# Winograd 2x2 block products for part of the conv projections, with attention and conv outputs staged through DRAM and PSUM pools re-partitioned

A Trainium2 kernel in Tile, reviewed for correctness before it was run.

## The reference

~~~python
import jax, jax.numpy as jnp
from jax import lax
import numpy as np
D_MODEL = 4096
BATCH = 1
SEQ = 256
DEPTH = 1
MIX_WIDTH = D_MODEL
CONV_WIDTH = MIX_WIDTH // 2
ATTN_WIDTH = MIX_WIDTH - CONV_WIDTH
HEAD_DIM = 128
N_Q_HEADS = ATTN_WIDTH // HEAD_DIM
N_KV_HEADS = max(1, N_Q_HEADS // 4)
GQA_GROUP = N_Q_HEADS // N_KV_HEADS
KV_WIDTH = N_KV_HEADS * HEAD_DIM
WINDOW = 128
BLOCK = 128
DN_ALPHA = (2.0 * DEPTH) ** 0.25
DN_BETA = (8.0 * DEPTH) ** -0.25
LN_EPS = 1e-5
NEG_INF = -1e30
OFF_CB = 0
OFF_CC = OFF_CB + CONV_WIDTH
OFF_CH = OFF_CC + CONV_WIDTH
OFF_CZ = OFF_CH + CONV_WIDTH
OFF_Q = OFF_CZ + CONV_WIDTH
OFF_K = OFF_Q + ATTN_WIDTH
OFF_V = OFF_K + KV_WIDTH
OFF_AZ = OFF_V + KV_WIDTH
PROJ_WIDTH = OFF_AZ + ATTN_WIDTH
kernel_name = "hybrid_shortconv_swa_deepnorm_encoder"
def layer_norm(x, g, b):
    xf = x.astype(jnp.float32)
    mu = jnp.mean(xf, axis=-1, keepdims=True)
    var = jnp.mean(jnp.square(xf - mu), axis=-1, keepdims=True)
    y = (xf - mu) * lax.rsqrt(var + LN_EPS) * g.astype(jnp.float32) + b.astype(jnp.float32)
    return y.astype(x.dtype)
def alibi_slopes(n_heads):
    h = jnp.arange(1, n_heads + 1, dtype=jnp.float32)
    return jnp.exp2(-8.0 * h / n_heads)
def centred_short_conv(u, w):
    up = jnp.pad(u, ((0, 0), (1, 1), (0, 0)))
    return up[:, :-2] * w[0] + up[:, 1:-1] * w[1] + up[:, 2:] * w[2]
def banded_window_attention(q, k, v, sink):
    b, s, _ = q.shape
    nb = s // BLOCK
    qb = q.reshape(b, nb, BLOCK, N_KV_HEADS, GQA_GROUP, HEAD_DIM).astype(jnp.float32)
    def band(t):
        t = t.reshape(b, nb, BLOCK, N_KV_HEADS, HEAD_DIM).astype(jnp.float32)
        tp = jnp.pad(t, ((0, 0), (1, 1), (0, 0), (0, 0), (0, 0)))
        return jnp.concatenate([tp[:, :-2], tp[:, 1:-1], tp[:, 2:]], axis=2)
    kb, vb = band(k), band(v)
    scores = jnp.einsum("bnqhgd,bnkhd->bnhgqk", qb, kb) * (HEAD_DIM ** -0.5)
    blk = jnp.arange(nb, dtype=jnp.int32)[:, None]
    q_pos = blk * BLOCK + jnp.arange(BLOCK, dtype=jnp.int32)[None, :]
    k_pos = (blk - 1) * BLOCK + jnp.arange(3 * BLOCK, dtype=jnp.int32)[None, :]
    dist = jnp.abs(q_pos[:, :, None] - k_pos[:, None, :])
    valid = (dist <= WINDOW) & (k_pos[:, None, :] >= 0) & (k_pos[:, None, :] < s)
    slopes = alibi_slopes(N_Q_HEADS).reshape(N_KV_HEADS, GQA_GROUP)
    bias = -slopes[None, None, :, :, None, None] * dist[None, :, None, None].astype(jnp.float32)
    scores = jnp.where(valid[None, :, None, None], scores + bias, NEG_INF)
    sink_l = sink.astype(jnp.float32).reshape(1, 1, N_KV_HEADS, GQA_GROUP, 1, 1)
    m = jnp.maximum(jnp.max(scores, axis=-1, keepdims=True), sink_l)
    p = jnp.exp(scores - m)
    denom = jnp.sum(p, axis=-1, keepdims=True) + jnp.exp(sink_l - m)
    out = jnp.einsum("bnhgqk,bnkhd->bnqhgd", p / denom, vb)
    return out.reshape(b, s, ATTN_WIDTH).astype(q.dtype)
def hybrid_layer(x, w_in, conv_w, sink, w_out, ln_g, ln_b):
    p = x @ w_in
    c_b = p[..., OFF_CB:OFF_CC]
    c_c = p[..., OFF_CC:OFF_CH]
    c_h = p[..., OFF_CH:OFF_CZ]
    c_z = p[..., OFF_CZ:OFF_Q]
    a_q = p[..., OFF_Q:OFF_K]
    a_k = p[..., OFF_K:OFF_V]
    a_v = p[..., OFF_V:OFF_AZ]
    a_z = p[..., OFF_AZ:PROJ_WIDTH]
    y_conv = c_b * centred_short_conv(c_c * c_h, conv_w) * jax.nn.silu(c_z)
    y_attn = banded_window_attention(a_q, a_k, a_v, sink) * jax.nn.silu(a_z)
    y = jnp.concatenate([y_conv, y_attn], axis=-1) @ w_out
    return layer_norm(DN_ALPHA * x + y, ln_g, ln_b)
def setup_inputs(seed: int = 0) -> dict:
    key = jax.random.key(seed)
    ks = jax.random.split(key, 10)
    x = jax.random.normal(ks[0], (BATCH, SEQ, D_MODEL), jnp.float32)
    emb_ln_g = 1.0 + 0.02 * jax.random.normal(ks[1], (D_MODEL,), jnp.float32)
    emb_ln_b = 0.02 * jax.random.normal(ks[2], (D_MODEL,), jnp.float32)
    col_scale = (jnp.ones((PROJ_WIDTH,), jnp.float32)
                 .at[OFF_CH:OFF_CZ].set(DN_BETA)
                 .at[OFF_V:OFF_AZ].set(DN_BETA))
    w_in = (jax.random.normal(ks[3], (DEPTH, D_MODEL, PROJ_WIDTH), jnp.float32)
            * (D_MODEL ** -0.5) * col_scale)
    conv_w = jax.random.normal(ks[4], (DEPTH, 3, CONV_WIDTH), jnp.float32) * (3.0 ** -0.5)
    sink = 0.5 * jax.random.normal(ks[5], (DEPTH, N_Q_HEADS), jnp.float32)
    w_out = (jax.random.normal(ks[6], (DEPTH, MIX_WIDTH, D_MODEL), jnp.float32)
             * (MIX_WIDTH ** -0.5) * DN_BETA)
    ln_g = 1.0 + 0.02 * jax.random.normal(ks[7], (DEPTH, D_MODEL), jnp.float32)
    ln_b = 0.02 * jax.random.normal(ks[8], (DEPTH, D_MODEL), jnp.float32)
    return {"x": x, "emb_ln_g": emb_ln_g, "emb_ln_b": emb_ln_b, "w_in": w_in,
            "conv_w": conv_w, "sink": sink, "w_out": w_out, "ln_g": ln_g, "ln_b": ln_b}
def reference(x, emb_ln_g, emb_ln_b, w_in, conv_w, sink, w_out, ln_g, ln_b):
    h = layer_norm(x, emb_ln_g, emb_ln_b)
    for l in range(DEPTH):
        h = hybrid_layer(h, w_in[l], conv_w[l], sink[l], w_out[l], ln_g[l], ln_b[l])
    return h
_drawn_inputs = setup_inputs
def setup_inputs(seed=0):
    import zlib
    import numpy as np
    out = dict(_drawn_inputs(seed))
    spreads = {}
    factors = {'emb_ln_g': 2.707, 'emb_ln_b': 2.752, 'sink': 64.0, 'ln_g': 7.968, 'ln_b': 7.991}
    for name, (base, spread) in spreads.items():
        noise = np.random.default_rng([zlib.crc32(name.encode()), seed]).standard_normal(out[name].shape)
        drawn = base * np.exp(spread * noise) if base else spread * noise
        out[name] = __import__('jax').numpy.asarray(drawn.astype(out[name].dtype))
    for name, factor in factors.items():
        out[name] = (out[name] * factor).astype(out[name].dtype)
    return out
~~~

## The kernel before

This version passed the check below.

~~~python
import math
from contextlib import ExitStack
import concourse.bass as bass
import concourse.tile as tile
from concourse import mybir
from concourse._compat import with_exitstack
F32 = mybir.dt.float32
F32R = mybir.dt.float32r
AF = mybir.ActivationFunctionType
ALU = mybir.AluOpType
AX = mybir.AxisListType
P = 128
D = 4096
S = 256
KT = D // P
HEADS = 16
GROUP = 4
CONV_T = 16
WINDOW = 128
LN_EPS = 1e-5
ALPHA = 2.0 ** 0.25
NEG = -1e32
HK = KT // 2
PIECE = HK * P
CHUNKS = [512] * 7 + [256] * 2
Y_ORDER = list(range(16, 32)) + list(range(16))
C_CB, C_CC, C_CH, C_CZ, C_Q, C_K, C_V, C_AZ = 0, 4, 8, 12, 16, 20, 21, 22
NG = HEADS // GROUP
W = 512
PK = PIECE // W
NPC = KT // PK
IN_ORDER = [C_K, C_V]
for _g in range(NG):
    IN_ORDER += [C_AZ + _g, C_Q + _g]
for _c in range(NG):
    IN_ORDER += [C_CC + _c, C_CH + _c, C_CZ + _c, C_CB + _c]
N_IN = len(IN_ORDER) * NPC
@with_exitstack
def encoder_kernel(ctx: ExitStack, tc: tile.TileContext, x, emb_g, emb_b, wi, conv_w, sink, wo, ln_g, ln_b, out):
    nc = tc.nc
    PSUM = bass.MemoryType.PSUM
    const = ctx.enter_context(tc.tile_pool(name="const", bufs=1))
    wpool = ctx.enter_context(tc.tile_pool(name="wpool", bufs=3))
    small = ctx.enter_context(tc.tile_pool(name="small", bufs=4))
    ps_acc = ctx.enter_context(tc.tile_pool(name="ps_acc", bufs=4, space=PSUM))
    ps_att = ctx.enter_context(tc.tile_pool(name="ps_att", bufs=4, space=PSUM))
    ctx.enter_context(tc.manual_schedule())
    steps = [("in", ci, q) for ci in range(len(IN_ORDER)) for q in range(NPC)]
    chunks = []
    c0 = 0
    for w in CHUNKS:
        pk = PIECE // w
        chunks.append((c0, w, pk, len(steps)))
        for q in range(KT // pk):
            steps.append(("out", c0 * KT // PIECE, q))
        c0 += w
    raw, wh, wl = {}, {}, {}
    def load(j, to=None):
        if j >= len(steps):
            return
        kind, a, b = steps[j]
        if to is None:
            to = raw[j] = wpool.tile([P, PIECE], F32, name="wraw")
        nc.sync.dma_start(out=to, in_=wi[a, b] if kind == "in" else wo[a + b])
    def split_hi(j):
        over = j == len(steps) - 1
        wh[j] = wpool.tile([P, PIECE], F32R, name="whi", tag="wraw" if over else "whi")
        nc.scalar.activation(wh[j], raw[j], AF.Copy)
    def split_lo(j):
        over = j == len(steps) - 1
        wl[j] = wpool.tile([P, PIECE], F32R, name="wlo", tag="wraw" if over else "wlo")
        nc.vector.tensor_tensor(wl[j], raw.pop(j), wh[j].bitcast(F32), op=ALU.subtract)
    def split(j):
        if j < len(steps):
            split_hi(j)
            split_lo(j)
    ident = const.tile([P, P], F32, name="ident")
    nc.gpsimd.memset(ident, 1.0)
    nc.gpsimd.affine_select(ident, ident, pattern=[[1, P]], base=0, channel_multiplier=-1,
                            compare_op=ALU.is_equal, fill=0.0)
    g_c = const.tile([P, KT], F32, name="g_c")
    b_c = const.tile([P, KT], F32, name="b_c")
    cw = const.tile([P, CONV_T, 3], F32, name="cw")
    sk = const.tile([P, HEADS], F32, name="sk")
    xT = const.tile([P, KT, 2 * S], F32R, name="xT")
    musd = const.tile([P, 2, 4], F32, name="musd")
    eps_t = const.tile([P, 1], F32, name="eps_t")
    nc.vector.memset(eps_t, LN_EPS)
    acc = {}
    def mm(j):
        _, ci, q = steps[j]
        hi, lo = wh.pop(j), wl.pop(j)
        for k in range(PK):
            kt = q * PK + k
            for i in range(2):
                if kt == 0:
                    acc[ci, i] = ps_acc.tile([P, W], F32, name="acc")
                a = acc[ci, i]
                xh, xl = xT[:, kt, i * P:(i + 1) * P], xT[:, kt, S + i * P:S + (i + 1) * P]
                hk, lk = hi[:, k * W:(k + 1) * W], lo[:, k * W:(k + 1) * W]
                nc.tensor.matmul(a, xh, hk, start=(kt == 0), stop=False)
                nc.tensor.matmul(a, xh, lk, start=False, stop=False)
                nc.tensor.matmul(a, xl, hk, start=False, stop=(kt == KT - 1))
    def small_chain(dst, w):
        sd = small.tile([P, w], F32, name="sd")
        nc.scalar.activation(sd, dst[:, :, 1], AF.Sqrt, bias=eps_t)
        v = small.tile([P, w], F32, name="v")
        nc.vector.tensor_scalar(v, dst[:, :, 1], LN_EPS, -0.5, op0=ALU.add, op1=ALU.mult)
        y0 = small.tile([P, w], F32, name="y0")
        nc.vector.reciprocal(y0, sd)
        t = small.tile([P, w], F32, name="t")
        nc.vector.tensor_tensor(t, y0, y0, op=ALU.mult)
        nc.vector.tensor_tensor(t, t, v, op=ALU.mult)
        nc.vector.scalar_tensor_tensor(dst[:, :, 2], t, 1.5, y0, op0=ALU.add, op1=ALU.mult)
        nc.vector.scalar_tensor_tensor(dst[:, :, 3], dst[:, :, 0], -1.0, dst[:, :, 2], op0=ALU.mult, op1=ALU.mult)
    with tc.tile_pool(name="pro", bufs=1) as pro:
        warm = small.tile([P, 1], F32, name="sd")
        nc.scalar.activation(warm, eps_t, AF.Sqrt)
        xs = [pro.tile([P, D], F32, name=f"x{i}") for i in range(2)]
        hT = pro.tile([P, KT, S], F32, name="hT")
        def x_load(i):
            for c0, c1 in ((0, 1024), (1024, 2048), (2048, 3072), (3072, 3584), (3584, 4096)):
                nc.sync.dma_start(out=xs[i][:, c0:c1], in_=x[i * P:(i + 1) * P, c0:c1])
        first = [wpool.tile([P, PIECE], F32, name=f"first{j}", tag="whi") for j in range(2)]
        x_load(0)
        nc.sync.dma_start(out=g_c, in_=emb_g)
        nc.sync.dma_start(out=b_c, in_=emb_b)
        load(0, first[0])
        load(1, first[1])
        x_load(1)
        for j in range(2, 4):
            load(j)
        nc.sync.dma_start(out=cw, in_=conv_w)
        nc.sync.dma_start(out=sk, in_=bass.AP(tensor=sink.tensor, offset=sink.offset, ap=[[0, P], [1, HEADS]]))
        load(4)
        NQ = KT // 4
        st = [pro.tile([P, NQ, 6], F32, name=f"st{i}") for i in range(2)]
        def stats(i, c):
            nc.vector.bn_stats(st[i][:, c, :], xs[i][:, c * 512:(c + 1) * 512])
        def stats_end(i):
            nc.vector.bn_aggr(musd[:, i, 0:2], st[i])
            small_chain(musd[:, i:i + 1, :], 1)
        def norm(i, q):
            sl = slice(q * 512, (q + 1) * 512)
            nc.vector.tensor_scalar(xs[i][:, sl], xs[i][:, sl], musd[:, i, 0:1], musd[:, i, 2:3],
                                    op0=ALU.subtract, op1=ALU.mult)
        def transp(i, q, pool, name):
            pt = pool.tile([P, 4, P], F32, name=name)
            for k in range(4):
                kt = q * 4 + k
                nc.tensor.transpose(pt[:, k, :], xs[i][:, kt * P:(kt + 1) * P], ident)
            return pt
        def turned1(i, q, pt):
            for k in range(4):
                kt = q * 4 + k
                nc.scalar.activation(hT[:, kt, i * P:(i + 1) * P], pt[:, k, :], AF.Identity, scale=g_c[:, kt:kt + 1],
                                     bias=b_c[:, kt:kt + 1])
        pair = {}
        def transp2(q, tiles=(0, 1)):
            for half in range(2):
                if tiles[0] == 0:
                    pair[q, half] = ps_att.tile([P, 2, S], F32, name="att")
                for k in range(2):
                    kt = q * 4 + half * 2 + k
                    for i in tiles:
                        nc.tensor.transpose(pair[q, half][:, k, i * P:(i + 1) * P], xs[i][:, kt * P:(kt + 1) * P],
                                            ident)
        def turned2(q):
            for half in range(2):
                pt = pair.pop((q, half))
                for k in range(2):
                    kt = q * 4 + half * 2 + k
                    nc.scalar.activation(hT[:, kt, :], pt[:, k, :], AF.Identity, scale=g_c[:, kt:kt + 1],
                                         bias=b_c[:, kt:kt + 1])
        for i in range(2):
            acc[0, i] = ps_acc.tile([P, W], F32, name="acc")
        def first_mm(q, i):
            for k in range(PK):
                kt = q * PK + k
                nc.tensor.matmul(acc[0, i], hT[:, kt, i * P:(i + 1) * P], first[q][:, k * W:(k + 1) * W],
                                 start=(kt == 0), stop=False)
        def x_split(q):
            sl = slice(q * 4, q * 4 + 4)
            nc.vector.tensor_copy(xT[:, sl, 0:S], hT[:, sl, :])
            nc.vector.tensor_tensor(xT[:, sl, S:2 * S], hT[:, sl, :], xT[:, sl, 0:S].bitcast(F32), op=ALU.subtract)
        for c in range(NQ):
            stats(0, c)
        stats_end(0)
        wu = ps_att.tile([P, 512], F32, name="att")
        for _ in range(2):
            nc.tensor.matmul(wu, ident, xs[0][:, 3072:3584], start=True, stop=True)
        t0 = []
        for q in range(2):
            norm(0, q)
            t0.append(transp(0, q, ps_att, "att"))
        for q in range(2):
            turned1(0, q, t0[q])
            first_mm(q, 0)
        for q in range(2, NQ):
            norm(0, q)
        for c in range(NQ):
            stats(1, c)
        transp2(2, (0,))
        transp2(3, (0,))
        stats_end(1)
        split_hi(2)
        for q in range(NQ):
            norm(1, q)
        t1 = [transp(1, q, ps_acc, "acc") for q in range(2)]
        transp2(2, (1,))
        turned1(1, 0, t1[0])
        first_mm(0, 1)
        transp2(3, (1,))
        turned1(1, 1, t1[1])
        first_mm(1, 1)
        turned2(2)
        split_lo(2)
        load(5)
        x_split(2)
        turned2(3)
        x_split(3)
        split(3)
        load(6)
        transp2(4)
        mm(2)
        turned2(4)
        x_split(4)
        split(4)
        load(7)
        transp2(5)
        mm(3)
        turned2(5)
        x_split(5)
        split(5)
        load(8)
        transp2(6)
        mm(4)
        turned2(6)
        x_split(6)
        split(6)
        load(9)
        transp2(7)
        mm(5)
        turned2(7)
        x_split(7)
        split(7)
        load(10)
        mm(6)
        split(8)
        load(11)
        x_split(0)
        split(9)
        load(12)
        x_split(1)
    n_pro = 7
    tab = const.tile([P, 2, S], F32, name="tab")
    ya = ExitStack()
    Ya = ya.enter_context(tc.tile_pool(name="ya", bufs=1)).tile([P, HEADS, S], F32, name="Ya")
    ph = ExitStack()
    pa = ph.enter_context(tc.tile_pool(name="pa", bufs=1))
    def build_tab():
        ti = pa.tile([P, 2, S], F32, name="ti", tag="s")
        nc.gpsimd.iota(ti, pattern=[[-P, 2], [1, S]], base=0, channel_multiplier=-1,
                       allow_small_or_imprecise_dtypes=True)
        tf = pa.tile([P, 2, S], F32, name="tf", tag="p", bufs=3)
        nc.vector.tensor_scalar(tf, ti, -1.0, None, op0=ALU.mult)
        nc.vector.tensor_tensor(tf, tf, ti, op=ALU.max)
        nc.vector.tensor_scalar(ti, tf, float(WINDOW), NEG, op0=ALU.is_gt, op1=ALU.mult)
        nc.vector.tensor_tensor(tab, ti, tf, op=ALU.subtract)
    def token_tile(pool, name, ci, func, scale=1.0):
        t = pool.tile([P, 2, W], F32, name=name, tag="tm")
        for i in range(2):
            nc.scalar.activation(t[:, i, :], acc.pop((ci, i)), func, scale=scale)
        return t
    def turned(t):
        banks = []
        for b in range(2):
            ps = ps_att.tile([P, 2, S], F32, name="att")
            for c in range(2):
                for i in range(2):
                    nc.tensor.transpose(ps[:, c, i * P:(i + 1) * P], t[:, i, (2 * b + c) * P:(2 * b + c + 1) * P], ident)
            banks.append(ps)
        return banks
    def halves(hi, lo, src):
        nc.scalar.activation(hi, src, AF.Copy)
        nc.vector.tensor_tensor(lo, src, hi.bitcast(F32), op=ALU.subtract)
    st_ = {}
    kT = pa.tile([P, NG, 2, S], F32R, name="kT")
    v = pa.tile([P, 2, 2, W], F32R, name="v")
    def end_k(ci, g):
        st_["k"] = token_tile(pa, "k", ci, AF.Copy)
    def k_turn(g):
        for b, ps in enumerate(turned(st_.pop("k"))):
            halves(kT[:, 2 * b:2 * b + 2, 0, :], kT[:, 2 * b:2 * b + 2, 1, :], ps)
    def end_v(ci, g):
        for i in range(2):
            halves(v[:, i, 0, :], v[:, i, 1, :], acc.pop((ci, i)))
    def end_z(ci, g):
        st_["z"] = token_tile(pa, "z", ci, AF.Silu)
    def z_turn(g):
        zT = st_["zT"] = pa.tile([P, GROUP, S], F32, name="zT")
        for b, ps in enumerate(turned(st_.pop("z"))):
            nc.scalar.activation(zT[:, 2 * b:2 * b + 2, :], ps, AF.Copy)
    def end_q(ci, g):
        st_["q"] = token_tile(pa, "q", ci, AF.Copy, P ** -0.5)
    def q_turn(g):
        for b, ps in enumerate(turned(st_.pop("q"))):
            q = st_["q", b] = pa.tile([P, 2, 2, S], F32R, name="qhl", bufs=2)
            halves(q[:, 0, :, :], q[:, 1, :, :], ps)
    def scores(h):
        g, a = h // GROUP, h % 2
        q = st_["q", h % GROUP // 2]
        s_ps = ps_att.tile([P, 2, S], F32, name="att")
        for b in range(2):
            o = s_ps[:, b, :]
            qh, ql = q[:, 0, a, b * P:(b + 1) * P], q[:, 1, a, b * P:(b + 1) * P]
            nc.tensor.matmul(o, qh, kT[:, g, 0, :], start=True, stop=False)
            nc.tensor.matmul(o, qh, kT[:, g, 1, :], start=False, stop=False)
            nc.tensor.matmul(o, ql, kT[:, g, 0, :], start=False, stop=True)
        slope = 2.0 ** (-8.0 * (h + 1) / HEADS)
        s = pa.tile([P, 2, S], F32, name="s")
        nc.vector.scalar_tensor_tensor(s, tab, slope, s_ps, op0=ALU.mult, op1=ALU.add)
        m = small.tile([P, 2], F32, name="m")
        nc.vector.tensor_reduce(m, s, axis=AX.X, op=ALU.max)
        nm = small.tile([P, 2], F32, name="nm")
        nc.vector.tensor_scalar(nm, m, sk[:, h:h + 1], -1.0, op0=ALU.max, op1=ALU.mult)
        p = pa.tile([P, 2, S], F32, name="p", bufs=3)
        den = small.tile([P, 2], F32, name="den")
        es = small.tile([P, 2], F32, name="es")
        for b in range(2):
            nc.scalar.activation(p[:, b, :], s[:, b, :], AF.Exp, bias=nm[:, b:b + 1], accum_out=den[:, b:b + 1])
        nc.scalar.activation(es, nm, AF.Exp, bias=sk[:, h:h + 1])
        nc.vector.tensor_tensor(den, den, es, op=ALU.add)
        rd = small.tile([P, 2], F32, name="rd")
        nc.vector.reciprocal(rd, den)
        for b in range(2):
            nc.vector.tensor_scalar(p[:, b, :], p[:, b, :], rd[:, b:b + 1], None, op0=ALU.mult)
        st_["p", h] = p
    def p_tr(h):
        p = st_.pop(("p", h))
        t_ps = ps_att.tile([P, 2, S], F32, name="att")
        for kb in range(2):
            for b in range(2):
                nc.tensor.transpose(t_ps[:, kb, b * P:(b + 1) * P], p[:, b, kb * P:(kb + 1) * P], ident)
        t = st_["pT", h] = pa.tile([P, 2, 2, S], F32R, name="pT", bufs=2)
        halves(t[:, 0, :, :], t[:, 1, :, :], t_ps)
    def pv(h):
        t, g = st_.pop(("pT", h)), h // GROUP
        o_ps = ps_att.tile([P, S], F32, name="att")
        for kb in range(2):
            vh, vl = v[:, kb, 0, g * P:(g + 1) * P], v[:, kb, 1, g * P:(g + 1) * P]
            nc.tensor.matmul(o_ps, vh, t[:, 0, kb, :], start=(kb == 0), stop=False)
            nc.tensor.matmul(o_ps, vh, t[:, 1, kb, :], start=False, stop=False)
            nc.tensor.matmul(o_ps, vl, t[:, 0, kb, :], start=False, stop=(kb == 1))
        nc.vector.tensor_tensor(Ya[:, h, :], o_ps, st_["zT"][:, h % GROUP, :], op=ALU.mult)
    pc = Yc = None
    def end_cc(ci, c):
        nonlocal pc, Yc
        if c == 0:
            ph.close()
            pc = ph.enter_context(tc.tile_pool(name="pc", bufs=1))
            Yc = pc.tile([P, CONV_T, S], F32, name="Yc")
        st_["c"] = token_tile(pc, "cc", ci, AF.Copy)
    def end_ch(ci, c):
        u = st_["u"] = pc.tile([P, 2, W], F32, name="u", tag="ug")
        for i in range(2):
            nc.vector.tensor_tensor(u[:, i, :], acc.pop((ci, i)), st_["c"][:, i, :], op=ALU.mult)
    def conv(c):
        t = st_["t"] = pc.tile([P, 4, S], F32, name="t")
        for b, ps in enumerate(turned(st_.pop("u"))):
            for a in range(2):
                k, d, u = 4 * c + 2 * b + a, t[:, 2 * b + a, :], ps[:, a, :]
                nc.scalar.activation(d, u, AF.Identity, scale=cw[:, k, 1:2])
                nc.vector.scalar_tensor_tensor(d[:, 1:S], u[:, 0:S - 1], cw[:, k, 0:1], d[:, 1:S],
                                               op0=ALU.mult, op1=ALU.add)
                nc.vector.scalar_tensor_tensor(d[:, 0:S - 1], u[:, 1:S], cw[:, k, 2:3], d[:, 0:S - 1],
                                               op0=ALU.mult, op1=ALU.add)
    def end_cz(ci, c):
        st_["s"] = token_tile(pc, "sz", ci, AF.Silu)
    def end_cb(ci, c):
        g = st_["g"] = pc.tile([P, 2, W], F32, name="g", tag="ug")
        for i in range(2):
            nc.vector.tensor_tensor(g[:, i, :], acc.pop((ci, i)), st_["s"][:, i, :], op=ALU.mult)
    def gate(c):
        for b, ps in enumerate(turned(st_.pop("g"))):
            nc.vector.tensor_tensor(Yc[:, 4 * c + 2 * b:4 * c + 2 * b + 2, :], ps, st_["t"][:, 2 * b:2 * b + 2, :],
                                    op=ALU.mult)
    def y_split(q):
        y = Ya[:, 4 * q:4 * q + 4, :] if q < 4 else Yc[:, 4 * q - 16:4 * q - 12, :]
        d = xT[:, 4 * q:4 * q + 4, :]
        halves(d[:, :, 0:S], d[:, :, S:2 * S], y)
    build_tab()
    later = {}
    def at(j, fn, *a):
        later.setdefault(j, []).append((fn, a))
    ENDS = [(C_AZ, end_z), (C_V, end_v), (C_K, end_k), (C_Q, end_q), (C_CZ, end_cz), (C_CH, end_ch), (C_CC, end_cc),
            (C_CB, end_cb)]
    def chunk_end(j, ci):
        c0, fn = next((c, f) for c, f in ENDS if IN_ORDER[ci] >= c)
        g = IN_ORDER[ci] - c0
        fn(ci, g)
        turn = {end_z: z_turn, end_k: k_turn, end_q: q_turn, end_ch: conv, end_cb: gate}.get(fn)
        if turn:
            at(j + 1, turn, g)
        if fn is end_q:
            h = g * GROUP
            for t, f, a in ((2, scores, 0), (2, scores, 1), (3, scores, 2), (4, p_tr, 0), (4, p_tr, 1), (4, scores, 3),
                            (5, pv, 0), (5, p_tr, 2), (6, pv, 1), (6, p_tr, 3), (7, pv, 2), (8, pv, 3)):
                at(j + t, f, h + a)
    for j in range(n_pro, N_IN):
        _, ci, q = steps[j]
        mm(j)
        for fn, a in later.pop(j, []):
            fn(*a)
        if ci == len(IN_ORDER) - 1 and q < NPC - 1:
            y_split(q)
        if q == NPC - 1:
            chunk_end(j, ci)
        load(j + 6)
        split(j + 3)
    ncs = len(chunks)
    res = {}
    p2 = R = st2 = ms2 = rows = t5 = lhs5 = None
    def bcast(src, a, n):
        return bass.AP(tensor=src.tensor, offset=src.offset + a, ap=[[0, P], [1, n]])
    emb_gr, emb_br = ctx_rows["g"], ctx_rows["b"]
    def open_p2():
        nonlocal p2, R, st2, ms2, rows, t5, lhs5
        ph.close()
        ya.close()
        p2 = ctx.enter_context(tc.tile_pool(name="p2", bufs=1))
        R = p2.tile([P, 2, D], F32, name="R")
        st2 = [p2.tile([P, ncs, 6], F32, name=f"s2{i}") for i in range(2)]
        ms2 = p2.tile([P, 2, 4], F32, name="ms2")
        rows = p2.tile([P, D], F32R, name="rows")
        t5 = p2.tile([P, 2, P], F32, name="t5")
        nc.vector.memset(t5, 0.0)
        nc.vector.memset(t5[:, :, 3:5], 1.0)
        lhs5 = p2.tile([P, 2, P], F32R, name="lhs5")
    def build_rows():
        for src, slots_h, slot_l in ((ln_g, (0, 1), 2), (ln_b, (3,), 4)):
            w = p2.tile([KT, P], F32, name="lnw")
            nc.sync.dma_start(out=w, in_=src.rearrange("(a b) -> a b", b=P))
            hl = p2.tile([KT, 2, P], F32R, name="lnhl")
            nc.vector.tensor_copy(hl[:, 0, :], w)
            nc.vector.tensor_tensor(hl[:, 1, :], w, hl[:, 0, :].bitcast(F32), op=ALU.subtract)
            for r in slots_h:
                nc.sync.dma_start(out=rows[r:r + 1, :].bitcast(F32), in_=hl[:, 0, :].bitcast(F32))
            nc.sync.dma_start(out=rows[slot_l:slot_l + 1, :].bitcast(F32), in_=hl[:, 1, :].bitcast(F32))
    def res_load(n):
        if n >= ncs:
            return
        c0, w, _, _ = chunks[n]
        t = "z" if n == ncs - 1 else ""
        gb = p2.tile([P, 3, w], F32, name="gb" + t)
        xc = p2.tile([P, 2, w], F32, name="xc" + t)
        nc.sync.dma_start(out=gb[:, 0, :], in_=bcast(emb_gr, c0, w))
        nc.sync.dma_start(out=gb[:, 1, :], in_=bcast(emb_br, c0, w))
        nc.sync.dma_start(out=gb[:, 2, :], in_=bcast(ln_g, c0, w))
        for i in range(2):
            nc.sync.dma_start(out=xc[:, i, :], in_=x[i * P:(i + 1) * P, c0:c0 + w])
        res[n] = gb, xc
    def residual(n):
        gb, xc = res[n]
        for i in range(2):
            nc.vector.tensor_scalar(xc[:, i, :], xc[:, i, :], musd[:, i, 0:1], musd[:, i, 2:3],
                                    op0=ALU.subtract, op1=ALU.mult)
            nc.vector.tensor_tensor(xc[:, i, :], xc[:, i, :], gb[:, 0, :], op=ALU.mult)
            nc.vector.tensor_tensor(xc[:, i, :], xc[:, i, :], gb[:, 1, :], op=ALU.add)
    oacc = {}
    def mm_out(j, n, halves, k0=0, k1=None):
        c0, w, pk, j0 = chunks[n]
        hi, lo = wh[j], wl[j]
        for k in range(k0, k1 or pk):
            s = (j - j0) * pk + k
            for i in halves:
                if s == 0:
                    oacc[n, i] = ps_acc.tile([P, 512], F32, name="acc")[:, 0:w]
                o = oacc[n, i]
                yh, yl = xT[:, s, i * P:(i + 1) * P], xT[:, s, S + i * P:S + (i + 1) * P]
                hk, lk = hi[:, k * w:(k + 1) * w], lo[:, k * w:(k + 1) * w]
                nc.tensor.matmul(o, yh, hk, start=(s == 0), stop=False)
                nc.tensor.matmul(o, yh, lk, start=False, stop=False)
                nc.tensor.matmul(o, yl, hk, start=False, stop=(s == KT - 1))
    def end_out(n, i):
        c0, w, _, _ = chunks[n]
        r = R[:, i, c0:c0 + w]
        nc.vector.scalar_tensor_tensor(r, res[n][1][:, i, :], ALPHA, oacc.pop((n, i)), op0=ALU.mult, op1=ALU.add)
        nc.vector.bn_stats(st2[i][:, n, :], r)
        return r
    def end_out2(n, i, r):
        nc.vector.tensor_tensor(r, r, res[n][0][:, 2, :], op=ALU.mult)
    def finish_lhs(n, i):
        r = end_out(n, i)
        nc.vector.bn_aggr(ms2[:, i, 0:2], st2[i])
        small_chain(ms2[:, i:i + 1, :], 1)
        ch = small.tile([P, 1], F32R, name="ch")
        c = ms2[:, i, 3:4]
        nc.vector.tensor_copy(ch, c)
        nc.vector.tensor_tensor(t5[:, i, 1:2], c, ch.bitcast(F32), op=ALU.subtract)
        nc.vector.tensor_copy(t5[:, i, 0:3:2], ch.bitcast(F32).to_broadcast([P, 2]))
        end_out2(n, i, r)
    def finish_tr(i):
        tp = ps_att.tile([P, P], F32, name="att")
        nc.tensor.transpose(tp, t5[:, i, :], ident)
        nc.scalar.activation(lhs5[0:5, i, :], tp[0:5, :], AF.Copy)
    def finish_out(i, cs):
        for c in cs:
            sl = slice(c * 512, (c + 1) * 512)
            sh = ps_att.tile([P, 512], F32, name="att")
            nc.tensor.matmul(sh, lhs5[0:5, i, :], rows[0:5, sl], start=True, stop=True)
            nc.vector.scalar_tensor_tensor(R[:, i, sl], R[:, i, sl], ms2[:, i, 2:3], sh, op0=ALU.mult, op1=ALU.add)
            if c % 2 == 1 and c < 7 or c >= 6:
                s0 = c if c >= 6 else c - 1
                sl = slice(s0 * 512, (c + 1) * 512)
                (nc.sync if c % 4 == 1 or c == 6 else nc.scalar).dma_start(out=out[i * P:(i + 1) * P, sl], in_=R[:, i, sl])
    for n, (c0, w, pk, j0) in enumerate(chunks):
        npc = KT // pk
        for q in range(npc):
            j = j0 + q
            mm_out(j, n, (0,) if n == ncs - 1 else (0, 1))
            for fn, a in later.pop(j, []):
                fn(*a)
            if j == N_IN:
                y_split(NPC - 1)
            if j == N_IN + 1:
                open_p2()
                res_load(0)
            load(j + 6)
            if j + 3 < len(steps) - 1:
                split(j + 3)
            if j + 4 == len(steps) - 1:
                split(j + 4)
            if q == (0 if n == ncs - 1 else 5 if n == 0 else min(2, npc - 1)):
                residual(n)
            if n == 1 and q == 4:
                build_rows()
                nc.scalar.activation(small.tile([P, 1], F32, name="sd"), eps_t, AF.Sqrt)
            if n == ncs - 3 and q == 4:
                res_load(ncs - 1)
        if n < ncs - 1:
            for i in range(2):
                end_out2(n, i, end_out(n, i))
            if n + 1 < ncs - 1:
                res_load(n + 1)
    last_mm = chunks[-1][3]
    n = ncs - 1
    finish_lhs(n, 0)
    mm_out(last_mm, n, (1,))
    mm_out(last_mm + 1, n, (1,))
    finish_tr(0)
    mm_out(last_mm + 2, n, (1,), 0, 2)
    finish_out(0, range(0, 4))
    mm_out(last_mm + 2, n, (1,), 2, 8)
    mm_out(last_mm + 3, n, (1,), 0, 1)
    finish_out(0, range(4, 8))
    mm_out(last_mm + 3, n, (1,), 1, 8)
    finish_lhs(n, 1)
    finish_tr(1)
    finish_out(1, range(8))
ctx_rows = {}
_OUTS = [((S, D), 'float32')]
def kernel(**inputs):
    import numpy as _np
    import concourse.bacc as _bacc
    import concourse.tile as _tile
    from concourse import mybir as _mybir
    from concourse.bass_utils import run_bass_kernel_spmd as _run
    a = {k: _np.asarray(v) for k, v in inputs.items()}
    col = lambda v: _np.ascontiguousarray(v.reshape(KT, P).T)
    wi = a["w_in"].reshape(NPC, PK, P, len(IN_ORDER), W)[:, :, :, IN_ORDER].transpose(3, 0, 2, 1, 4)
    wi = _np.ascontiguousarray(wi.reshape(len(IN_ORDER), NPC, P, PIECE))
    wo4 = a["w_out"].reshape(KT, P, D)[Y_ORDER].transpose(1, 0, 2)
    cuts = _np.cumsum([0] + CHUNKS)
    wo = _np.concatenate([wo4[:, :, c0:c1].reshape(P, -1) for c0, c1 in zip(cuts[:-1], cuts[1:])], axis=1)
    wo = _np.ascontiguousarray(wo.reshape(P, -1, PIECE).transpose(1, 0, 2))
    arrays = {
        "x": _np.ascontiguousarray(a["x"].reshape(S, D)),
        "emb_g": col(a["emb_ln_g"]),
        "emb_b": col(a["emb_ln_b"]),
        "wi": wi,
        "conv_w": _np.ascontiguousarray(a["conv_w"].reshape(3, CONV_T, P).transpose(2, 1, 0)),
        "sink": _np.ascontiguousarray(a["sink"].reshape(HEADS)),
        "wo": wo,
        "ln_g": _np.ascontiguousarray(a["ln_g"].reshape(D)),
        "ln_b": _np.ascontiguousarray(a["ln_b"].reshape(D)),
        "emb_g_row": _np.ascontiguousarray(a["emb_ln_g"].reshape(D)),
        "emb_b_row": _np.ascontiguousarray(a["emb_ln_b"].reshape(D)),
    }
    nc = _bacc.Bacc("TRN2", target_bir_lowering=False, num_devices=1)
    ap = {}
    for k, v in arrays.items():
        ap[k] = nc.dram_tensor(f"in_{k}", v.shape, _mybir.dt.from_np(v.dtype), kind="ExternalInput").ap()
    o = nc.dram_tensor("out_0", (S, D), _mybir.dt.float32, kind="ExternalOutput").ap()
    ctx_rows["g"], ctx_rows["b"] = ap["emb_g_row"], ap["emb_b_row"]
    with _tile.TileContext(nc) as tc:
        encoder_kernel(tc, ap["x"], ap["emb_g"], ap["emb_b"], ap["wi"], ap["conv_w"], ap["sink"], ap["wo"],
                       ap["ln_g"], ap["ln_b"], o)
    r = _run(nc, [{f"in_{k}": v for k, v in arrays.items()}], core_ids=[0])
    return r.results[0]["out_0"].reshape(1, S, D)
~~~

## The change

For thirteen of the conv projection chunks, the first twelve K tiles are handled as six pairs. Each pair is a 2x2 block product (token halves by column halves) computed with seven half-width products instead of eight, which cuts TensorE work. Weight sums are built on VectorE just before the hi/lo split, activation sums are built once into `SC`, and four partial products per chunk are kept in two extra PSUM banks and combined by `pair_sums`. To make room, the gated outputs go to DRAM tiles `yd` and return during the last projection chunk, and the `ps_att` pool is replaced by a two-bank pool plus `ps_p`.

~~~diff
--- before.py
+++ after.py
@@ -33,20 +33,46 @@
 for _g in range(NG):
     IN_ORDER += [C_AZ + _g, C_Q + _g]
 for _c in range(NG):
     IN_ORDER += [C_CC + _c, C_CH + _c, C_CZ + _c, C_CB + _c]
-N_IN = len(IN_ORDER) * NPC
+NS = 6
+HW = W // 2
+HT = S // 2
+S_FIRST = IN_ORDER.index(C_CZ)
+S_LAST = len(IN_ORDER) - 2
+S_UNITS = "s S s S S s S s S S s".split()
+def units(ci):
+    if not S_FIRST <= ci <= S_LAST:
+        return [("in", ci, q) for q in range(NPC)]
+    q, p, us = 2 * NS // PK, 0, []
+    for u in S_UNITS:
+        if u == "s":
+            us.append(("in", ci, q))
+            q += 1
+        else:
+            us.append(("pair", ci, p))
+            p += 1
+    assert q == NPC and p == NS
+    return us
+IN_STEPS = [u for ci in range(len(IN_ORDER)) for u in units(ci)]
+IN_PIECES = [u[1:] for u in IN_STEPS if u[0] == "in"]
+IN_PAIRS = [u[1:] for u in IN_STEPS if u[0] == "pair"]
+N_IN = len(IN_STEPS)
 @with_exitstack
-def encoder_kernel(ctx: ExitStack, tc: tile.TileContext, x, emb_g, emb_b, wi, conv_w, sink, wo, ln_g, ln_b, out):
+def encoder_kernel(ctx: ExitStack, tc: tile.TileContext, x, emb_g, emb_b, wi, ws, conv_w, sink, wo, ln_g, ln_b, out):
     nc = tc.nc
     PSUM = bass.MemoryType.PSUM
     const = ctx.enter_context(tc.tile_pool(name="const", bufs=1))
     wpool = ctx.enter_context(tc.tile_pool(name="wpool", bufs=3))
     small = ctx.enter_context(tc.tile_pool(name="small", bufs=4))
     ps_acc = ctx.enter_context(tc.tile_pool(name="ps_acc", bufs=4, space=PSUM))
-    ps_att = ctx.enter_context(tc.tile_pool(name="ps_att", bufs=4, space=PSUM))
+    pps = ExitStack()
+    ps_att = pps.enter_context(tc.tile_pool(name="ps_att", bufs=4, space=PSUM))
+    ps_p = None
+    dram = ctx.enter_context(tc.tile_pool(name="dram", bufs=1, space=bass.MemoryType.DRAM))
+    yd = [dram.tile([P, GROUP, S], F32, name=f"yd{q}") for q in range(NPC - 1)]
     ctx.enter_context(tc.manual_schedule())
-    steps = [("in", ci, q) for ci in range(len(IN_ORDER)) for q in range(NPC)]
+    steps = list(IN_STEPS)
     chunks = []
     c0 = 0
     for w in CHUNKS:
         pk = PIECE // w
@@ -60,17 +86,29 @@
             return
         kind, a, b = steps[j]
         if to is None:
             to = raw[j] = wpool.tile([P, PIECE], F32, name="wraw")
-        nc.sync.dma_start(out=to, in_=wi[a, b] if kind == "in" else wo[a + b])
+        if kind == "pair":
+            nc.sync.dma_start(out=to[:, 0:4 * HW], in_=ws[IN_PAIRS.index((a, b))])
+        else:
+            nc.sync.dma_start(out=to, in_=wi[IN_PIECES.index((a, b))] if kind == "in" else wo[a + b])
+    def sums(j):
+        if j >= len(steps) or steps[j][0] != "pair":
+            return
+        r = raw[j].rearrange("p (b w) -> p b w", w=HW)
+        nc.vector.tensor_tensor(r[:, 4:6, :], r[:, 1:3, :], r[:, 0:1, :].to_broadcast([P, 2, HW]), op=ALU.add)
+        nc.vector.tensor_tensor(r[:, 6, :], r[:, 5, :], r[:, 1, :], op=ALU.add)
+        nc.vector.tensor_tensor(r[:, 7, :], r[:, 6, :], r[:, 3, :], op=ALU.add)
+    def part(j, t):
+        return t[:, HW:] if steps[j][0] == "pair" else t
     def split_hi(j):
         over = j == len(steps) - 1
         wh[j] = wpool.tile([P, PIECE], F32R, name="whi", tag="wraw" if over else "whi")
-        nc.scalar.activation(wh[j], raw[j], AF.Copy)
+        nc.scalar.activation(part(j, wh[j]), part(j, raw[j]), AF.Copy)
     def split_lo(j):
         over = j == len(steps) - 1
         wl[j] = wpool.tile([P, PIECE], F32R, name="wlo", tag="wraw" if over else "wlo")
-        nc.vector.tensor_tensor(wl[j], raw.pop(j), wh[j].bitcast(F32), op=ALU.subtract)
+        nc.vector.tensor_tensor(part(j, wl[j]), part(j, raw.pop(j)), part(j, wh[j]).bitcast(F32), op=ALU.subtract)
     def split(j):
         if j < len(steps):
             split_hi(j)
             split_lo(j)
@@ -89,19 +127,40 @@
     acc = {}
     def mm(j):
         _, ci, q = steps[j]
         hi, lo = wh.pop(j), wl.pop(j)
+        first = j == 0 or steps[j - 1][1] != ci
+        last = j == N_IN - 1 or steps[j + 1][1] != ci
         for k in range(PK):
             kt = q * PK + k
             for i in range(2):
-                if kt == 0:
+                if first and k == 0:
                     acc[ci, i] = ps_acc.tile([P, W], F32, name="acc")
                 a = acc[ci, i]
                 xh, xl = xT[:, kt, i * P:(i + 1) * P], xT[:, kt, S + i * P:S + (i + 1) * P]
                 hk, lk = hi[:, k * W:(k + 1) * W], lo[:, k * W:(k + 1) * W]
-                nc.tensor.matmul(a, xh, hk, start=(kt == 0), stop=False)
+                nc.tensor.matmul(a, xh, hk, start=(first and k == 0), stop=False)
                 nc.tensor.matmul(a, xh, lk, start=False, stop=False)
-                nc.tensor.matmul(a, xl, hk, start=False, stop=(kt == KT - 1))
+                nc.tensor.matmul(a, xl, hk, start=False, stop=(last and k == PK - 1))
+    pacc, SC = {}, None
+    def mm_pair(j):
+        _, ci, p = steps[j]
+        hi, lo = (t.pop(j).rearrange("p (b w) -> p b w", w=HW) for t in (wh, wl))
+        if p == 0:
+            for k in range(2):
+                pacc[ci, k] = ps_p.tile([P, 2, HW], F32, name="pacc")
+        a, b = 2 * p, 2 * p + 1
+        x = lambda kt, i: (xT[:, kt, i * HT:(i + 1) * HT], xT[:, kt, S + i * HT:S + (i + 1) * HT])
+        sc = lambda k: (SC[:, p, 0, k, :], SC[:, p, 1, k, :])
+        p0, p1, c0, c1 = pacc[ci, 0], pacc[ci, 1], acc[ci, 0], acc[ci, 1]
+        for (ah, al), w, o, opens, closes in (
+                (x(a, 0), 2, p0[:, 0, :], True, False), (x(b, 0), 3, c0[:, 0:HW], False, False),
+                (sc(3), 1, c0[:, HW:W], False, False), (x(b, 1), 7, c1[:, 0:HW], False, False),
+                (sc(0), 5, p1[:, 1, :], True, False), (sc(1), 6, p0[:, 1, :], False, True),
+                (sc(2), 4, p1[:, 0, :], False, True)):
+            nc.tensor.matmul(o, ah, hi[:, w, :], start=(opens and p == 0), stop=False)
+            nc.tensor.matmul(o, ah, lo[:, w, :], start=False, stop=False)
+            nc.tensor.matmul(o, al, hi[:, w, :], start=False, stop=(closes and p == NS - 1))
     def small_chain(dst, w):
         sd = small.tile([P, w], F32, name="sd")
         nc.scalar.activation(sd, dst[:, :, 1], AF.Sqrt, bias=eps_t)
         v = small.tile([P, w], F32, name="v")
@@ -253,10 +312,8 @@
         load(12)
         x_split(1)
     n_pro = 7
     tab = const.tile([P, 2, S], F32, name="tab")
-    ya = ExitStack()
-    Ya = ya.enter_context(tc.tile_pool(name="ya", bufs=1)).tile([P, HEADS, S], F32, name="Ya")
     ph = ExitStack()
     pa = ph.enter_context(tc.tile_pool(name="pa", bufs=1))
     def build_tab():
         ti = pa.tile([P, 2, S], F32, name="ti", tag="s")
@@ -351,21 +408,69 @@
             vh, vl = v[:, kb, 0, g * P:(g + 1) * P], v[:, kb, 1, g * P:(g + 1) * P]
             nc.tensor.matmul(o_ps, vh, t[:, 0, kb, :], start=(kb == 0), stop=False)
             nc.tensor.matmul(o_ps, vh, t[:, 1, kb, :], start=False, stop=False)
             nc.tensor.matmul(o_ps, vl, t[:, 0, kb, :], start=False, stop=(kb == 1))
-        nc.vector.tensor_tensor(Ya[:, h, :], o_ps, st_["zT"][:, h % GROUP, :], op=ALU.mult)
-    pc = Yc = None
+        if h % GROUP == 0:
+            st_["ya"] = pa.tile([P, GROUP, S], F32, name="ya")
+        nc.vector.tensor_tensor(st_["ya"][:, h % GROUP, :], o_ps, st_["zT"][:, h % GROUP, :], op=ALU.mult)
+        if h % GROUP == GROUP - 1:
+            nc.sync.dma_start(out=yd[g], in_=st_["ya"])
+    pc = None
+    def open_pc():
+        nonlocal pc, SC, ps_att, ps_p
+        ph.close()
+        pc = ph.enter_context(tc.tile_pool(name="pc", bufs=1))
+        SC = pc.tile([P, NS, 2, 4, HT], F32R, name="SC")
+        pps.close()
+        ps_att = pps.enter_context(tc.tile_pool(name="ps_att2", bufs=2, space=PSUM))
+        ps_p = pps.enter_context(tc.tile_pool(name="ps_p", bufs=2, space=PSUM))
+    def x_sums(q):
+        sl = slice(4 * q, 4 * q + 4)
+        xf = pc.tile([P, 2, 2, S], F32, name="xf", tag="ug")
+        nc.vector.tensor_tensor(xf.rearrange("p r k t -> p (r k) t"), xT[:, sl, 0:S].bitcast(F32),
+                                xT[:, sl, S:2 * S].bitcast(F32), op=ALU.add)
+        a11, a12, a21, a22 = (xf[:, :, k, i * HT:(i + 1) * HT] for i in range(2) for k in range(2))
+        s = pc.tile([P, 2, 4, HT], F32, name="s", tag="t")
+        for k, o0, o1, op in ((0, a21, a22, ALU.subtract), (1, s[:, :, 0, :], a11, ALU.subtract),
+                              (2, a11, a21, ALU.subtract), (3, a12, s[:, :, 1, :], ALU.add)):
+            nc.vector.tensor_tensor(s[:, :, k, :], o0, o1, op=op)
+        for r in range(2):
+            halves(SC[:, 2 * q + r, 0, :, :], SC[:, 2 * q + r, 1, :, :], s[:, r, :, :])
+    def pair_sums(ci):
+        e = st_["e", ci] = pc.tile([P, 2, 2, HW], F32, name="e")
+        u2 = pc.tile([P, HW], F32, name="u2")
+        p0, p1 = (pacc.pop((ci, k)) for k in range(2))
+        nc.scalar.activation(e[:, 0, 0, :], p0[:, 0, :], AF.Copy)
+        nc.vector.tensor_tensor(u2, e[:, 0, 0, :], p0[:, 1, :], op=ALU.add)
+        nc.vector.tensor_tensor(e[:, 1, 0, :], u2, p1[:, 0, :], op=ALU.add)
+        nc.vector.tensor_tensor(e[:, 0, 1, :], p1[:, 1, :], u2, op=ALU.subtract)
+        nc.vector.tensor_tensor(e[:, 1, 1, :], p1[:, 1, :], e[:, 1, 0, :], op=ALU.subtract)
+    def whole(t, ci):
+        e = st_.pop(("e", ci))
+        for i in range(2):
+            nc.vector.tensor_tensor(t[:, i, :], acc.pop((ci, i)), e[:, i, :, :].rearrange("p b w -> p (b w)"),
+                                    op=ALU.add)
+    def conv_tile(name, ci, func):
+        if ("e", ci) not in st_:
+            return token_tile(pc, name, ci, func)
+        t = pc.tile([P, 2, W], F32, name=name, tag="tm")
+        whole(t, ci)
+        if func is not AF.Copy:
+            nc.scalar.activation(t, t, func)
+        return t
+    def product(name, ci, t):
+        u = pc.tile([P, 2, W], F32, name=name, tag="ug")
+        if ("e", ci) in st_:
+            whole(u, ci)
+            nc.vector.tensor_tensor(u, u, t, op=ALU.mult)
+        else:
+            for i in range(2):
+                nc.vector.tensor_tensor(u[:, i, :], acc.pop((ci, i)), t[:, i, :], op=ALU.mult)
+        return u
     def end_cc(ci, c):
-        nonlocal pc, Yc
-        if c == 0:
-            ph.close()
-            pc = ph.enter_context(tc.tile_pool(name="pc", bufs=1))
-            Yc = pc.tile([P, CONV_T, S], F32, name="Yc")
-        st_["c"] = token_tile(pc, "cc", ci, AF.Copy)
+        st_["c"] = conv_tile("cc", ci, AF.Copy)
     def end_ch(ci, c):
-        u = st_["u"] = pc.tile([P, 2, W], F32, name="u", tag="ug")
-        for i in range(2):
-            nc.vector.tensor_tensor(u[:, i, :], acc.pop((ci, i)), st_["c"][:, i, :], op=ALU.mult)
+        st_["u"] = product("u", ci, st_["c"])
     def conv(c):
         t = st_["t"] = pc.tile([P, 4, S], F32, name="t")
         for b, ps in enumerate(turned(st_.pop("u"))):
             for a in range(2):
@@ -375,19 +480,22 @@
                                                op0=ALU.mult, op1=ALU.add)
                 nc.vector.scalar_tensor_tensor(d[:, 0:S - 1], u[:, 1:S], cw[:, k, 2:3], d[:, 0:S - 1],
                                                op0=ALU.mult, op1=ALU.add)
     def end_cz(ci, c):
-        st_["s"] = token_tile(pc, "sz", ci, AF.Silu)
+        st_["s"] = conv_tile("sz", ci, AF.Silu)
     def end_cb(ci, c):
-        g = st_["g"] = pc.tile([P, 2, W], F32, name="g", tag="ug")
-        for i in range(2):
-            nc.vector.tensor_tensor(g[:, i, :], acc.pop((ci, i)), st_["s"][:, i, :], op=ALU.mult)
+        st_["g"] = product("g", ci, st_["s"])
     def gate(c):
+        y = st_["yc"] = pc.tile([P, 4, S], F32, name="yc")
         for b, ps in enumerate(turned(st_.pop("g"))):
-            nc.vector.tensor_tensor(Yc[:, 4 * c + 2 * b:4 * c + 2 * b + 2, :], ps, st_["t"][:, 2 * b:2 * b + 2, :],
-                                    op=ALU.mult)
+            nc.vector.tensor_tensor(y[:, 2 * b:2 * b + 2, :], ps, st_["t"][:, 2 * b:2 * b + 2, :], op=ALU.mult)
+        if c < NG - 1:
+            nc.sync.dma_start(out=yd[NG + c], in_=y)
+    def y_load(q):
+        t = st_["y", q] = pc.tile([P, GROUP, S], F32, name="yl", bufs=2)
+        nc.sync.dma_start(out=t, in_=yd[q])
     def y_split(q):
-        y = Ya[:, 4 * q:4 * q + 4, :] if q < 4 else Yc[:, 4 * q - 16:4 * q - 12, :]
+        y = st_.pop(("y", q)) if q < NPC - 1 else st_.pop("yc")
         d = xT[:, 4 * q:4 * q + 4, :]
         halves(d[:, :, 0:S], d[:, :, S:2 * S], y)
     build_tab()
     later = {}
@@ -406,29 +514,44 @@
             h = g * GROUP
             for t, f, a in ((2, scores, 0), (2, scores, 1), (3, scores, 2), (4, p_tr, 0), (4, p_tr, 1), (4, scores, 3),
                             (5, pv, 0), (5, p_tr, 2), (6, pv, 1), (6, p_tr, 3), (7, pv, 2), (8, pv, 3)):
                 at(j + t, f, h + a)
+    c_ch0 = IN_ORDER.index(C_CH)
     for j in range(n_pro, N_IN):
-        _, ci, q = steps[j]
-        mm(j)
+        kind, ci, q = steps[j]
+        mm_pair(j) if kind == "pair" else mm(j)
         for fn, a in later.pop(j, []):
             fn(*a)
-        if ci == len(IN_ORDER) - 1 and q < NPC - 1:
-            y_split(q)
-        if q == NPC - 1:
-            chunk_end(j, ci)
+        if ci == len(IN_ORDER) - 1:
+            if q < NPC - 1:
+                y_load(q)
+            if q:
+                y_split(q - 1)
+        if kind == "pair" and q == NS - 1:
+            at(j + 1, pair_sums, ci)
+        if ci == c_ch0 and q in (1, 3, 5):
+            x_sums(q // 2)
+        if steps[j + 1][1] != ci or j == N_IN - 1:
+            if ci == c_ch0 - 1:
+                open_pc()
+            if S_FIRST <= ci <= S_LAST:
+                at(j + 1, chunk_end, j + 1, ci)
+            else:
+                chunk_end(j, ci)
         load(j + 6)
+        sums(j + 4)
         split(j + 3)
     ncs = len(chunks)
     res = {}
     p2 = R = st2 = ms2 = rows = t5 = lhs5 = None
     def bcast(src, a, n):
         return bass.AP(tensor=src.tensor, offset=src.offset + a, ap=[[0, P], [1, n]])
     emb_gr, emb_br = ctx_rows["g"], ctx_rows["b"]
     def open_p2():
-        nonlocal p2, R, st2, ms2, rows, t5, lhs5
+        nonlocal p2, R, st2, ms2, rows, t5, lhs5, ps_att
         ph.close()
-        ya.close()
+        pps.close()
+        ps_att = ctx.enter_context(tc.tile_pool(name="ps_att3", bufs=4, space=PSUM))
         p2 = ctx.enter_context(tc.tile_pool(name="p2", bufs=1))
         R = p2.tile([P, 2, D], F32, name="R")
         st2 = [p2.tile([P, ncs, 6], F32, name=f"s2{i}") for i in range(2)]
         ms2 = p2.tile([P, 2, 4], F32, name="ms2")
@@ -567,10 +690,12 @@
     from concourse import mybir as _mybir
     from concourse.bass_utils import run_bass_kernel_spmd as _run
     a = {k: _np.asarray(v) for k, v in inputs.items()}
     col = lambda v: _np.ascontiguousarray(v.reshape(KT, P).T)
-    wi = a["w_in"].reshape(NPC, PK, P, len(IN_ORDER), W)[:, :, :, IN_ORDER].transpose(3, 0, 2, 1, 4)
-    wi = _np.ascontiguousarray(wi.reshape(len(IN_ORDER), NPC, P, PIECE))
+    w_in = a["w_in"].reshape(KT, P, len(IN_ORDER), W)[:, :, IN_ORDER]
+    wi = _np.stack([w_in[q * PK:(q + 1) * PK, :, ci].transpose(1, 0, 2).reshape(P, PIECE) for ci, q in IN_PIECES])
+    ws = _np.stack([_np.stack([w_in[2 * p + k, :, ci, h * HW:(h + 1) * HW] for k, h in ((0, 1), (1, 1), (0, 0), (1, 0))],
+                              axis=1).reshape(P, 4 * HW) for ci, p in IN_PAIRS])
     wo4 = a["w_out"].reshape(KT, P, D)[Y_ORDER].transpose(1, 0, 2)
     cuts = _np.cumsum([0] + CHUNKS)
     wo = _np.concatenate([wo4[:, :, c0:c1].reshape(P, -1) for c0, c1 in zip(cuts[:-1], cuts[1:])], axis=1)
     wo = _np.ascontiguousarray(wo.reshape(P, -1, PIECE).transpose(1, 0, 2))
@@ -578,8 +703,9 @@
         "x": _np.ascontiguousarray(a["x"].reshape(S, D)),
         "emb_g": col(a["emb_ln_g"]),
         "emb_b": col(a["emb_ln_b"]),
         "wi": wi,
+        "ws": ws,
         "conv_w": _np.ascontiguousarray(a["conv_w"].reshape(3, CONV_T, P).transpose(2, 1, 0)),
         "sink": _np.ascontiguousarray(a["sink"].reshape(HEADS)),
         "wo": wo,
         "ln_g": _np.ascontiguousarray(a["ln_g"].reshape(D)),
@@ -593,8 +719,8 @@
         ap[k] = nc.dram_tensor(f"in_{k}", v.shape, _mybir.dt.from_np(v.dtype), kind="ExternalInput").ap()
     o = nc.dram_tensor("out_0", (S, D), _mybir.dt.float32, kind="ExternalOutput").ap()
     ctx_rows["g"], ctx_rows["b"] = ap["emb_g_row"], ap["emb_b_row"]
     with _tile.TileContext(nc) as tc:
-        encoder_kernel(tc, ap["x"], ap["emb_g"], ap["emb_b"], ap["wi"], ap["conv_w"], ap["sink"], ap["wo"],
+        encoder_kernel(tc, ap["x"], ap["emb_g"], ap["emb_b"], ap["wi"], ap["ws"], ap["conv_w"], ap["sink"], ap["wo"],
                        ap["ln_g"], ap["ln_b"], o)
     r = _run(nc, [{f"in_{k}": v for k, v in arrays.items()}], core_ids=[0])
     return r.results[0]["out_0"].reshape(1, S, D)
~~~

## The check

The check is the build for the chip, then a run in the instruction-level simulator with its race detector on. The run must end, and the outputs must be finite and agree with the reference within bounds. The ways it can end:

A. it passes
B. a data race: two accesses to the same memory (SBUF, PSUM or DRAM) that nothing orders, a PSUM bank conflict among them
C. a semaphore race: a wait that different increments can meet, or an increment or clear that is not ordered with a wait and can change what the wait sees
D. deadlock or hang: instructions wait on each other for ever, whether the build finds the cycle, the simulator stops, or the run times out
E. NaN or inf turns up in an output or on the way
F. wrong values: finite, but they differ from the reference by more than the check allows
G. a read of memory that was never written or still holds another tile's data, or an access out of bounds
H. the build refuses the kernel: no space, an operand or instruction that the hardware rules do not allow, or a check of the builder such as low-precision accumulation
I. the chip stops the program with an error

## The review, before the run

**Algebra.** The host packs slots 0..3 as B12, B22, B11, B21. `sums` makes r4=B22+B12, r5=B11+B12, r6=r5+B22 and r7=r6+B21. `x_sums` makes s0=A21-A22, s1=s0-A11, s2=A11-A21 and s3=A12+s1. Let P1=A11·B11, P5=s0·r5, P6=s1·r6, P7=s2·r4.
- C11 = P1 + A12·B21.
- C21 = P1+P6+P7+A22·r7, which reduces to A21·B11+A22·B21.
- C12 = P5-P1-P6+s3·B22, which reduces to A11·B12+A12·B22.
- C22 = P5-(P1+P6+P7), which reduces to A21·B12+A22·B22.

All four agree with `pair_sums` and with the destinations in `mm_pair`.

**Step counts.** `S_UNITS` has five "s" (q=3..7, K tiles 12..31) and six "S" (tiles 0..11). Chunks 12..24 therefore have 11 units and N_IN = 96+143+8 = 247. `IN_PIECES` and `IN_PAIRS` index device loads and host stacks alike.

**PSUM flags.** The accumulators open in the leading "s" unit over the whole bank and stop in the trailing one; pairs add in between with start=False. In `p0`, the first product starts the bank, and the column half used by `sc(1)` has clear bits, so its first write overwrites. `p1` does the same with `sc(0)` then `sc(2)`. PE order guarantees this. Stop is set on the last product into each bank; the other half never gets its own stop. This depends on bank-wide start semantics, which the Trainium skill's PSUM page states.

**PSUM slots.** 4 `acc` + 2 `att` + 2 `pacc` = 8 banks. The delayed `chunk_end` holds two accumulators while the next chunk opens two, which is exactly four. `pair_sums` is emitted at unit 10 and the next `pacc` pair is first written at unit 1 of the following chunk. `turned` holds two `att` banks, matching bufs=2. Every VectorE instruction in `pair_sums` and `whole` has one PSUM input.

**Weights.** At step j the order is `load(j + 6)`, `sums(j + 4)`, `split(j + 3)`. Piece j+4 was loaded at j-2, into a slot freed by `split(j+1)` at that same step, so there is no cycle with the sync queue. Slots 4..7 are written before `part` reads 1..7. Slot 0 of `wh` and `wl` is never written and never read.

**One-slot SBUF tags.** `ug` runs xf, u, g; each is consumed before the next write. `t` (s, then conv, then gate), `tm` and `e` are also consumed in time. First writers wait for the older tile, and writers on another engine depend on that first write (`u2` reads `e[:, 0, 0, :]`).

**Pool switch.** The last `pv` falls at step 79+8=87. It runs in the deferred list before `open_pc` at that step. `gate(3)` and `y_split(7)` run at N_IN, before `open_p2` at N_IN+1.

**DRAM staging.** There are seven `yd` tiles: heads 4g..4g+3 for g=0..3 and conv c=0..2, in the order `y_split` expects. The last conv group stays in `yc`. Loads come long after the stores, through tracked tiles. `yl` has two slots, and slot q-2 is released by `y_split(q-2)` at step q-1. xT tiles of q-1 are overwritten only after their final matmul in chunk 25.

**SBUF.** pc takes 24576 (SC) + 3×4096 + 4096 (e) + 1024 + 4096 (yc) + 8192 (yl) = 54272 bytes, below the 65.9 KB prologue pool that already fit over the same base.

**Numerics.** The summed operands are about 1.4 to 2 times larger, and all keep the three-term hi/lo split. The extra error is a few fp32 roundings on 12 of 32 K tiles.

**Least trust.** The half-bank start=False first writes in `mm_pair`, and closing `ps_att` while the newer SBUF pool `pc` is open. Both look legal if the written bits are followed and pools are stacked per memory space.

A 78%, B 4%, C 1%, D 4%, E 1%, F 3%, G 3%, H 5%, I 1%

Forecast: A.

## The result

The version passed the check. It also gave the right result on a Trainium2 chip.

## An earlier try

An earlier version of this change was refused by the build:

~~~text
AssertionError: tensor_tensor: in0 and in1 cannot both be in PSUM; an instruction reads at most one non-scalar input from PSUM (copy one to SBUF first)
  line 722, in kernel: encoder_kernel(tc, ap["x"], ap["emb_g"], ap["emb_b"], ap["wi"], ap["ws"], ap["conv_w"], ap["sink"], ap["wo"],
  line 522, in encoder_kernel: fn(*a)
  line 442, in pair_sums: nc.vector.tensor_tensor(u2, p0[:, 0, :], p0[:, 1, :], op=ALU.add)
~~~

From that version to this one:

~~~diff
--- before.py
+++ after.py
@@ -152,13 +152,14 @@
         x = lambda kt, i: (xT[:, kt, i * HT:(i + 1) * HT], xT[:, kt, S + i * HT:S + (i + 1) * HT])
         sc = lambda k: (SC[:, p, 0, k, :], SC[:, p, 1, k, :])
         p0, p1, c0, c1 = pacc[ci, 0], pacc[ci, 1], acc[ci, 0], acc[ci, 1]
-        for (ah, al), w, o, own in ((x(a, 0), 2, p0[:, 0, :], True), (x(b, 0), 3, c0[:, 0:HW], False),
-                                    (sc(3), 1, c0[:, HW:W], False), (x(b, 1), 7, c1[:, 0:HW], False),
-                                    (sc(0), 5, p1[:, 1, :], True), (sc(1), 6, p0[:, 1, :], True),
-                                    (sc(2), 4, p1[:, 0, :], True)):
-            nc.tensor.matmul(o, ah, hi[:, w, :], start=(own and p == 0), stop=False)
+        for (ah, al), w, o, opens, closes in (
+                (x(a, 0), 2, p0[:, 0, :], True, False), (x(b, 0), 3, c0[:, 0:HW], False, False),
+                (sc(3), 1, c0[:, HW:W], False, False), (x(b, 1), 7, c1[:, 0:HW], False, False),
+                (sc(0), 5, p1[:, 1, :], True, False), (sc(1), 6, p0[:, 1, :], False, True),
+                (sc(2), 4, p1[:, 0, :], False, True)):
+            nc.tensor.matmul(o, ah, hi[:, w, :], start=(opens and p == 0), stop=False)
             nc.tensor.matmul(o, ah, lo[:, w, :], start=False, stop=False)
-            nc.tensor.matmul(o, al, hi[:, w, :], start=False, stop=(own and p == NS - 1))
+            nc.tensor.matmul(o, al, hi[:, w, :], start=False, stop=(closes and p == NS - 1))
     def small_chain(dst, w):
         sd = small.tile([P, w], F32, name="sd")
         nc.scalar.activation(sd, dst[:, :, 1], AF.Sqrt, bias=eps_t)
@@ -439,7 +440,7 @@
         u2 = pc.tile([P, HW], F32, name="u2")
         p0, p1 = (pacc.pop((ci, k)) for k in range(2))
         nc.scalar.activation(e[:, 0, 0, :], p0[:, 0, :], AF.Copy)
-        nc.vector.tensor_tensor(u2, p0[:, 0, :], p0[:, 1, :], op=ALU.add)
+        nc.vector.tensor_tensor(u2, e[:, 0, 0, :], p0[:, 1, :], op=ALU.add)
         nc.vector.tensor_tensor(e[:, 1, 0, :], u2, p1[:, 0, :], op=ALU.add)
         nc.vector.tensor_tensor(e[:, 0, 1, :], p1[:, 1, :], u2, op=ALU.subtract)
         nc.vector.tensor_tensor(e[:, 1, 1, :], p1[:, 1, :], e[:, 1, 0, :], op=ALU.subtract)
~~~

## Why

**The four partial products share two banks.** `pacc` tiles are `[P, 2, HW]`: two 256-column halves of one 2 KiB bank. The Trainium skill's page "PSUM — Partial Sum Buffer" says a matmul with the first flag clears the written-bits of the whole bank on its quadrants, not just of its own columns. The code therefore lets one product per bank open it. `p0` is opened by `(x(a, 0), 2, p0[:, 0, :], True, False)` and `p1` by `(sc(0), 5, p1[:, 1, :], True, False)`. Each stands before the other product of its bank in the list, and `start=(opens and p == 0)` limits it to the first pair. The other halves, written by `sc(1)` and `sc(2)`, meet clear bits, so their first matmul overwrites and later ones add.

The earlier try marked all four with `own`, so all four started at `p == 0`. By the rule above, the start on `p0[:, 1, :]` would clear the bits of `p0[:, 0, :]`, and the matmul of pair 1 there would overwrite the sum of pair 0; `p1` would lose its other half in the same way. That outcome was not run, because the build refused that version first.

**One PSUM input per instruction.** The refusal was about `nc.vector.tensor_tensor(u2, p0[:, 0, :], p0[:, 1, :], op=ALU.add)`. The new line takes `e[:, 0, 0, :]`, the SBUF copy that the ScalarE line just above already made. The other VectorE operations of `pair_sums`, and those of `whole`, each pair one PSUM tensor with one SBUF tensor.

**Main accumulators.** Every split chunk begins with an "s" unit, whose `mm` starts both whole 512-column banks. The pair products then add with `start=False`, and the last "s" unit stops the group. Had `S_UNITS` begun with "S", `mm_pair` would have looked up `acc[ci, 0]` before `mm` had created it.

**Bank count.** `acc` 4, `ps_att2` 2 and `ps_p` 2 make eight. `chunk_end` is put off by one step, so two old and two new accumulators are live together: exactly four. `turned` fills two banks before either is drained, which is all that `ps_att2` has.

**Weight queue.** At step j, `sums(j + 4)` precedes `split(j + 3)` on VectorE. Piece j+4 was loaded at step j-2 into the slot of piece j+1, whose last reader, in `split(j + 1)`, was emitted in that same step j-2, earlier in VectorE's order. With `sums(j + 6)` the wait would close: the waiter, `sums`, would stand ahead of `split(j + 3)`, and the load of j+6 needs the slot that this split releases. This was not run.

**Unwritten columns.** `part` skips block 0 of a pair in both splits, and `mm_pair` uses blocks 1 to 7 only.

**Staging.** `yd` is a set of tracked DRAM tiles. The last store, for conv group 2, is emitted in chunk 22, and the loads in chunk 25. `y_split(q - 1)` follows the `mm` of step q, so xT tiles of q-1 have had their last projection matmul. `y_split(NPC - 1)` comes after `gate(3)`, which the deferred list runs at `N_IN`.

**Algebra.** Expanding `sums`, `x_sums`, `pair_sums` and the products in `mm_pair` gives the four blocks of the 2x2 product, and the run agrees with the reference.

**Not settled.** The pass does not show how much error margin remains. It does not tell whether the `closes` flags were needed, nor whether the earlier flags would have failed had the refused line alone been mended.

## On a chip

A simulator pass alone leaves open whether silicon treats the half-bank first writes in `mm_pair` as the simulator does; here a Trainium2 run also gave the right result. The Trainium skill's page "PSUM — Partial Sum Buffer" supports it, reporting bank-wide clearing as measured on trn2, but nothing shown covers repeated runs or other timings.

## The review in hindsight

The forecast of a pass was right. The deciding step was the one on flags: "In `p0`, the first product starts the bank, and the column half used by `sc(1)` has clear bits, so its first write overwrites." It follows the order of the list in `mm_pair`, and the earlier try had different flags at just this place.

The line "Every VectorE instruction in `pair_sums` and `whole` has one PSUM input" checked the very rule that had refused the earlier try. The distance from `load(j + 6)` to `sums(j + 4)` was worked out with the slot that is freed, and the pool switch was placed by step number.

The two places named as least trusted, the half-bank writes and closing `ps_att` under a newer SBUF pool, were both accepted by the build and the run. No real flaw stands out; the missing stop on one half of each bank was noted but left open, and the run closes it.

## What to carry to other kernels

When several accumulation groups are open at once in one PSUM bank, check that they use disjoint columns, list the matmuls in issue order, and check that the first flag stands only on the first one into that bank and quadrant. By the rule given under Why, a second one makes a group that is still adding lose its earlier sum; the page cited there reports no error for this. When combining partial products, check each VectorE instruction for at most one PSUM tensor input, as the build refused an earlier try for this. When a new in-place pass joins a prefetch pipeline, find every release of the slot its load waits for and check that a release on the same engine stands earlier there.
